# A change to a kernel

A Trainium2 kernel in raw Bass for eight cores. Each change is traced through the code before it is run; then its result is given, and at the end why.

## The reference

~~~python
import jax, jax.numpy as jnp
from jax import lax
import numpy as np
D_MODEL = 1024
BATCH = 8
SEQ = 4096
DEPTH = 4
N_META = 16
N_MIXERS = 3
D_FF = 2816
NORMS_PER_LAYER = 6
RMS_EPS = 1e-6
CONV_WIDTH = 3
GLA_HEADS = 4
GLA_DK = D_MODEL // 2
GLA_DV = D_MODEL
GLA_HK = GLA_DK // GLA_HEADS
GLA_HV = GLA_DV // GLA_HEADS
GLA_RANK = 16
GLA_GATE_NORMALIZER = 16.0
GLA_CHUNK = 64
GLA_IN = 2 * GLA_DK + 2 * GLA_DV + GLA_RANK
SB_HEADS = 16
SB_HEAD_DIM = D_MODEL // SB_HEADS
SB_BLOCK = 128
N_A = (DEPTH + 2) // 3
N_B = (DEPTH + 1) // 3
N_C = DEPTH // 3
kernel_name = 'hybrid_conv_gla_stickbreaking_macaron'
def rmsnorm(x, g):
    xf = x.astype(jnp.float32)
    xf = xf * lax.rsqrt(jnp.mean(xf * xf, axis=-1, keepdims=True) + RMS_EPS)
    return (xf * g.astype(jnp.float32)).astype(x.dtype)
def swiglu(x, w_in, w_out):
    gate, up = jnp.split(x @ w_in, 2, axis=-1)
    return (jax.nn.silu(gate) * up) @ w_out
def short_conv_mixer(x, w_in, conv_w, w_out):
    L = x.shape[1]
    b, c, h = jnp.split(x @ w_in, 3, axis=-1)
    u = c * h
    up = jnp.pad(u, ((0, 0), (CONV_WIDTH - 1, 0), (0, 0)))
    conv = sum(conv_w[tap] * up[:, tap:tap + L] for tap in range(CONV_WIDTH))
    return (b * conv) @ w_out
def gla_mixer(x, w_in, w_gate_up, b_gate, norm_g, w_out):
    Bsz, L, _ = x.shape
    f32 = jnp.float32
    q, k, v, g, a = jnp.split(x @ w_in, [GLA_DK, 2 * GLA_DK, 2 * GLA_DK + GLA_DV, 2 * GLA_DK + 2 * GLA_DV], axis=-1)
    log_a = jax.nn.log_sigmoid((a @ w_gate_up + b_gate).astype(f32)) / GLA_GATE_NORMALIZER
    pad = GLA_CHUNK - N_META
    padf = lambda t: jnp.pad(t.astype(f32), ((0, 0), (pad, 0), (0, 0)))
    q, k, v, log_a = padf(q) * (GLA_HK ** -0.5), padf(k), padf(v), padf(log_a)
    n_chunks = (L + pad) // GLA_CHUNK
    def chunked(t, hd):
        return t.reshape(Bsz, n_chunks, GLA_CHUNK, GLA_HEADS, hd).transpose(1, 0, 3, 2, 4)
    qc, kc, vc = chunked(q, GLA_HK), chunked(k, GLA_HK), chunked(v, GLA_HV)
    bc = jnp.cumsum(chunked(log_a, GLA_HK), axis=3)
    causal = jnp.tril(jnp.ones((GLA_CHUNK, GLA_CHUNK), bool))[:, :, None]
    def step(S, inp):
        qi, ki, vi, bi = inp
        diff = bi[:, :, :, None, :] - bi[:, :, None, :, :]
        decay = jnp.exp(jnp.where(causal, diff, -jnp.inf))
        att = jnp.einsum('bhtd,bhsd,bhtsd->bhts', qi, ki, decay)
        o = jnp.einsum('bhts,bhsv->bhtv', att, vi) + jnp.einsum('bhtd,bhdv->bhtv', qi * jnp.exp(bi), S)
        b_last = bi[:, :, -1:, :]
        S = jnp.exp(b_last[:, :, 0, :, None]) * S + jnp.einsum('bhsd,bhsv->bhdv', ki * jnp.exp(b_last - bi), vi)
        return S, o
    S0 = jnp.zeros((Bsz, GLA_HEADS, GLA_HK, GLA_HV), f32)
    _, o = lax.scan(step, S0, (qc, kc, vc, bc))
    o = o.transpose(1, 0, 3, 2, 4).reshape(Bsz, n_chunks * GLA_CHUNK, GLA_HEADS, GLA_HV)[:, pad:]
    o = rmsnorm(o, norm_g).reshape(Bsz, L, GLA_DV).astype(x.dtype)
    return (o * jax.nn.silu(g)) @ w_out
def stick_breaking_mixer(x, w_in, w_out):
    Bsz, L, _ = x.shape
    f32 = jnp.float32
    q, k, v = jnp.split(x @ w_in, 3, axis=-1)
    heads = lambda t: t.reshape(Bsz, L, SB_HEADS, SB_HEAD_DIM).transpose(0, 2, 1, 3)
    q = heads(q).astype(f32) * (SB_HEAD_DIM ** -0.5)
    k, v = heads(k).astype(f32), heads(v)
    bounds = [(0, N_META)] + [(N_META + i * SB_BLOCK, N_META + (i + 1) * SB_BLOCK)
                              for i in range((L - N_META) // SB_BLOCK)]
    outs = []
    for t0, t1 in bounds:
        z = jnp.einsum('bhtd,bhsd->bhts', q[:, :, t0:t1], k[:, :, :t1])
        strict = jnp.arange(t1)[None, :] < jnp.arange(t0, t1)[:, None]
        log_1m = jnp.where(strict, jax.nn.log_sigmoid(-z), 0.0)
        tail = lax.cumsum(log_1m, axis=3, reverse=True) - log_1m
        w = jnp.where(strict, jnp.exp(jax.nn.log_sigmoid(z) + tail), 0.0)
        outs.append(jnp.einsum('bhts,bhsd->bhtd', w.astype(v.dtype), v[:, :, :t1]))
    o = jnp.concatenate(outs, axis=2).transpose(0, 2, 1, 3).reshape(Bsz, L, D_MODEL)
    return o @ w_out
def setup_inputs(seed: int = 0) -> dict:
    key = jax.random.key(seed)
    ks = jax.random.split(key, 16)
    f32 = jnp.float32
    nrm = lambda kk, shape, fan_in: jax.random.normal(kk, shape, f32) * (fan_in ** -0.5)
    return {
        'x': jax.random.normal(ks[0], (BATCH, SEQ, D_MODEL), f32),
        'meta_tokens': jax.random.normal(ks[1], (N_META, D_MODEL), f32),
        'norm_gains': 1.0 + 0.05 * jax.random.normal(ks[2], (DEPTH, NORMS_PER_LAYER, D_MODEL), f32),
        'ffn_w_in': nrm(ks[3], (DEPTH, 2, D_MODEL, 2 * D_FF), D_MODEL),
        'ffn_w_out': nrm(ks[4], (DEPTH, 2, D_FF, D_MODEL), D_FF),
        'conv_w_in': nrm(ks[5], (N_A, D_MODEL, 3 * D_MODEL), D_MODEL),
        'conv_w': nrm(ks[6], (N_A, CONV_WIDTH, D_MODEL), CONV_WIDTH),
        'conv_w_out': nrm(ks[7], (N_A, D_MODEL, D_MODEL), D_MODEL),
        'gla_w_in': nrm(ks[8], (N_B, D_MODEL, GLA_IN), D_MODEL),
        'gla_w_gate_up': nrm(ks[9], (N_B, GLA_RANK, GLA_DK), GLA_RANK),
        'gla_b_gate': 0.1 * jax.random.normal(ks[10], (N_B, GLA_DK), f32),
        'gla_norm': 1.0 + 0.05 * jax.random.normal(ks[11], (N_B, GLA_HV), f32),
        'gla_w_out': nrm(ks[12], (N_B, GLA_DV, D_MODEL), GLA_DV),
        'sb_w_in': nrm(ks[13], (N_C, D_MODEL, 3 * D_MODEL), D_MODEL),
        'sb_w_out': nrm(ks[14], (N_C, D_MODEL, D_MODEL), D_MODEL),
    }
def reference(x, meta_tokens, norm_gains, ffn_w_in, ffn_w_out, conv_w_in, conv_w, conv_w_out,
              gla_w_in, gla_w_gate_up, gla_b_gate, gla_norm, gla_w_out, sb_w_in, sb_w_out):
    Bsz = x.shape[0]
    meta = jnp.broadcast_to(meta_tokens[None].astype(x.dtype), (Bsz, N_META, D_MODEL))
    h = jnp.concatenate([meta, x], axis=1)
    for i in range(DEPTH):
        g = norm_gains[i]
        h = h + 0.5 * rmsnorm(swiglu(rmsnorm(h, g[0]), ffn_w_in[i, 0], ffn_w_out[i, 0]), g[1])
        kind, j = i % N_MIXERS, i // N_MIXERS
        u = rmsnorm(h, g[2])
        if kind == 0:
            m = short_conv_mixer(u, conv_w_in[j], conv_w[j], conv_w_out[j])
        elif kind == 1:
            m = gla_mixer(u, gla_w_in[j], gla_w_gate_up[j], gla_b_gate[j], gla_norm[j], gla_w_out[j])
        else:
            m = stick_breaking_mixer(u, sb_w_in[j], sb_w_out[j])
        h = h + rmsnorm(m, g[3])
        h = h + 0.5 * rmsnorm(swiglu(rmsnorm(h, g[4]), ffn_w_in[i, 1], ffn_w_out[i, 1]), g[5])
    return h[:, N_META:]
~~~

## The kernel

This version passes the check below. Parts that the changes do not touch are left out, as marked.

~~~python
# ... lines 1 to 3 stand in the diff
import concourse.mybir as mybir
from concourse.bass_utils import run_bass_kernel_spmd
F32 = mybir.dt.float32
BF16 = mybir.dt.bfloat16
ALU = mybir.AluOpType
AF = mybir.ActivationFunctionType
D = 1024
DFF = 2816
NMETA = 16
# ... lines 13 to 21 stand in the diff
        self.rd = []
# ... lines 23 to 28 stand in the diff
class Graph:
    def __init__(self, nc):
        self.nc = nc
        self.ops = []
# ... lines 33 to 38 stand in the diff
        o.eng = eng
        o.calls = calls
        o.seq = len(self.ops)
        o.key = self.pos if self.key is None else self.key
        if self.key is None and eng in ("act", "dve", "pool"):
            o.key -= self.BONUS
        o.dur = dur
        o.lat = lat
        o.nbytes = nbytes
        o.buf = buf
        o.waited = False
        deps = set()
        for b in r:
            deps.update(b.w)
        for b in w:
            if b.w or b.rd:
                b.prev = b.w + b.rd
            deps.update(b.prev)
            b.w = [o]
            b.rd = []
        for b in wp:
            if b.rd:
                b.prev = b.w + b.rd
                b.w = []
                b.rd = []
            deps.update(b.prev)
            b.w.append(o)
        for b in r:
            b.rd.append(o)
        deps.discard(o)
        if after is not None:
            deps.add(after)
        o.deps = deps
        self.ops.append(o)
# ... lines 73 to 90 stand in the diff
    def schedule(self):
        ops = self.ops
# ... lines 93 to 101 left out
        free = {e: 0.0 for e in ENGS}
        dmafree = 0.0
# ... lines 104 to 108 left out
        while len(order) < n:
# ... lines 110 to 121 left out
            while f and f[0][0] <= t:
                _, k, s = heapq.heappop(f)
                heapq.heappush(av[e], (k, s))
            _, s = heapq.heappop(av[e])
# ... lines 126 to 133 stand in the diff
                o.fin = t + o.dur + o.lat
            order.append(o)
# ... lines 136 to 148 left out
    def emit(self):
# ... lines 150 to 153 left out
        for e in ENGS[:4]:
            esem[e] = len(sems)
            sems.append(nc.alloc_semaphore("e_" + e))
        bufsem = {}
        for o in order:
            if o.eng == "sp" and o.buf.sem is None:
                o.buf.sem = len(sems)
                sems.append(nc.alloc_semaphore("d_%s_%d" % (o.buf.name, len(sems))))
# ... lines 162 to 165 left out
        for o in order:
# ... lines 167 to 169 left out
            for d in o.deps:
                if d.eng == "pe" and e == "pe":
                    continue
                s, v = (d.buf.sem, d.val) if d.eng == "sp" else (esem[d.eng], d.val)
# ... lines 174 to 187 left out
            waits.append(out)
# ... lines 189 to 203 left out
        for o, ws in zip(order, waits):
            eng = E[o.eng]
            tg = [(sems[s], d.val if d.eng == "sp" else d.cnt) for s, d in ws]
# ... lines 207 to 214 left out
            if o.eng == "sp":
                ins.then_inc(sems[o.buf.sem], 16)
            elif o.waited:
                ins.then_inc(sems[esem[o.eng]], 1)
        last = {}
        for o in order:
            if o.eng == "sp":
                last[o.buf.sem] = o.val
# ... lines 223 to 227 left out
def build(L, phases=None, plan_only=False):
    NP = L + NMETA
    NT = L // 512
# ... lines 231 to 234 left out
        return nc.dram_tensor(name, list(shape), F32, kind="ExternalInput").ap()
    x_d = din("x", (L, D))
    meta_d = din("meta_tokens", (NMETA, D))
    gains_d = din("norm_gains", (4, 6, D))
# ... lines 239 to 251 left out
    KINDS = []
# ... lines 253 to 257 left out
    def idram(name, shape, dt=BF16):
        return nc.dram_tensor(name, list(shape), dt, kind="Internal").ap()
# ... lines 260 to 263 left out
        T = Tile()
        T.t = t
        T.t0 = 512 * t
        T.n = 512 if t < NT - 1 else 528
        T.blocks = [(i, 128 * i, 128) for i in range(4)]
        T.splits = [(0, 512)]
        T.chains = [(T.t0, 256), (T.t0 + 256, 256)]
# ... lines 271 to 275 left out
    NB = 4 * NT + 1
    NKB = 2 * NT + 1
    h_d = idram("h_scr", [NB, 128, D], F32)
# ... lines 279 to 284 stand in the diff
        if off is None:
            off = cur[0]
# ... lines 287 to 293 stand in the diff
    identf = full(at("identf", (32, 32), F32))
    Ub = full(at("Ub", (128, 128), BF16))
# ... lines 296 to 299 left out
    stt = full(at("stt", (128, 64), F32))
    halo = full(at("halo", (128, 2, 8, 2), F32))
# ... lines 302 to 308 stand in the diff
    hid = full(at("hid", (128, 22, 528), BF16))
# ... lines 310 to 316 stand in the diff
        cur[0] = X0
    region()
# ... lines 319 to 330 stand in the diff
    kg = [full(at("kg%d" % i, (128, 4, 128), BF16)) for i in range(2)]
    kdT = full(at("kdT", (128, 4, 128), BF16))
    kd = [full(at("kd%d" % i, (128, 512), BF16)) for i in range(2)]
    vsb = [full(at("vsb%d" % i, (128, D), BF16)) for i in range(2)]
    sgm = full(at("sgm", (128, D), F32))
    sgt = [full(at("sgt%d" % i, (128, D), F32)) for i in range(2)]
# ... lines 337 to 342 stand in the diff
    tt = [full(at("tt%d" % i, (128, 512), F32)) for i in range(2)]
# ... lines 344 to 352 stand in the diff
    cB = Buf("const")
    gcB = Buf("gcol")
# ... lines 355 to 361 stand in the diff
    hidB = [[Buf("hid%d" % m), Buf("hid%d" % m)] for m in range(22)]
# ... lines 363 to 369 stand in the diff
    stgB = [Buf("stg%d" % i) for i in range(2)]
    hid2B = [[Buf("hid2_%d" % m), Buf("hid2_%d" % m)] for m in range(22)]
    cvoB = [Buf("cvo%d" % i) for i in range(2)]
    convBufs = stgB + cvoB + [x for y in hid2B for x in y]
    wguB, aB, m01B, kdTB, sgmB, ogB = Buf("wgu"), Buf("a"), Buf("m01"), Buf("kdT"), Buf("sgm"), Buf("og")
    SstB = [Buf("Sst") for _ in range(4)]
    SbfB = [[Buf("Sbf") for _ in range(4)] for _ in range(2)]
# ... lines 377 to 385 stand in the diff
        rr[name] = i
        return i % n
    def pe(mms, r, w):
        calls = []
        dur = 0.0
        for kind, a, b, c, st, sp in mms:
            N = int(np.prod(a.shape[1:]))
            if kind == "T":
                calls.append(("transpose", dict(out=a, in_=b, identity=c)))
                dur += 90.0
            else:
                calls.append(("matmul", dict(out=a, lhsT=b, rhs=c, start=st, stop=sp, skip_group_check=True)))
                dur += max(N / 2.4 + 3.0, 90.0)
        return g.op("pe", calls, r=r, w=w, dur=dur, lat=60.0)
    def nfree(ap):
        return int(np.prod(ap.shape[1:]))
    def act(out, in_, func, r, w, wp=(), bias=None, scale=None, accum=None):
        kw = dict(out=out, in_=in_, func=func)
        ex = 0.0
        if bias is not None:
            kw["bias"] = bias
            if not isinstance(bias, float):
                ex = 93.0
        if scale is not None:
            kw["scale"] = scale
        if accum is not None:
            kw["accum_out"] = accum
        if accum is not None:
            ex += 190.0
        return g.op("act", [("activation", kw)], r=r, w=w, wp=wp, dur=nfree(in_) / 1.2 + 60 + ex, lat=130.0)
    def acopy(out, in_, r, w, wp=(), mul=None):
        c = ("copy", dict(out=out, in_=in_)) if mul is None else ("mul", dict(out=out, in_=in_, mul=mul))
        return g.op("act", [c], r=r, w=w, wp=wp, dur=nfree(in_) / 1.2 + 60, lat=180.0)
    def dve(m, r, w, wp=(), n=512, fast=1, extra=0.0, **kw):
        return g.op("dve", [(m, kw)], r=r, w=w, wp=wp, dur=(n / fast + 110) / 0.96 + extra, lat=40.0)
    def pool(m, r, w, wp=(), n=512, rate=2.9, extra=0.0, **kw):
        return g.op("pool", [(m, kw)], r=r, w=w, wp=wp, dur=n * rate + 100 + extra, lat=70.0)
    def dma(out, in_, buf, r=(), w=(), wp=(), after=None):
        nb = int(np.prod(in_.shape)) * mybir.dt.size(in_.dtype)
        nb = max(nb, int(np.prod(out.shape)) * mybir.dt.size(out.dtype))
        return g.op("sp", [("dma_start", dict(out=out, in_=in_))], r=r, w=w, wp=wp, dur=350.0, nbytes=nb, buf=buf, after=after)
    ps = dict(n=8, p=0)
    def bank1():
        i = ps["p"] % ps["n"]
        ps["p"] += 1
        return bank(i), bankB[i]
    def bank2():
        if ps["p"] % 2:
            ps["p"] += 1
        i = ps["p"] % ps["n"]
        ps["p"] += 2
        return pp[i // 2][:, :], [bankB[i], bankB[i + 1]]
# ... lines 438 to 498 left out
    def convert(p, u, engs, dst=None):
# ... lines 500 to 502 left out
        aft = g.lastpe if own else None
# ... lines 504 to 549 left out
    def res_load(dd, db, i):
        if id(db[i]) in rescache:
            s = rescache[id(db[i])]
            return wres[:, s, :], wresB[s]
        s = rot("wres", 24)
# ... lines 555 to 561 stand in the diff
        if p != FIRST:
            return [(h_d[gb, 0:nb, :], 0, nb)], [hB[gb]]
        lo = T.t0 + off
# ... lines 565 to 584 stand in the diff
        k = rot("xn", 2)
        if nb == 128:
            pool("tensor_scalar", [hinB[i], rsB], [xnB[k]], n=1024, rate=1.0, extra=130.0, out=xn[k], in0=hin[i],
                 scalar1=rs, scalar2=1.0, op0=ALU.mult, op1=ALU.mult)
        else:
# ... lines 590 to 617 stand in the diff
            s = grow_ph.index(p)
            rr["grow"] = s
        else:
# ... lines 621 to 638 stand in the diff
                                     in0=hres[i][0:nb, :], in1=tmp[k][0:nb, :], op=ALU.add)
        gb = 4 * T.t + b
        if p != LAST:
            dma(h_d[gb, 0:nb, :], hres[i][0:nb, :], hresB[i], r=[hresB[i]], w=[hB[gb]])
        else:
            lo = T.t0 + off
            a = NMETA if lo == 0 else 0
            dma(out_d[lo + a - NMETA:lo + nb - NMETA, :], hres[i][a:nb, :], hresB[i], r=[hresB[i]], w=[hB[gb]])
    def hb(m, off, n, hB_=None):
        hB_ = hidB if hB_ is None else hB_
        r = []
        if off < 256:
            r.append(hB_[m][0])
        if off + n > 256:
# ... lines 653 to 662 stand in the diff
                mm = []
                for k in range(k0, min(K, k0 + step)):
                    for c in range(2):
                        mm.append(("M", py[0:nb, 512 * c:512 * c + 512], hd[:, k, off:off + nb], wl[k][0][:, 512 * c:512 * c + 512], k == 0, k == K - 1))
                rb = []
                for k in range(k0, min(K, k0 + step)):
                    rb += hb(k, off, nb, hdB) + [wl[k][1]]
# ... lines 670 to 676 stand in the diff
        for q in range(2):
            pe([("M", dst, wap[:, k, 0:m], xs(k), k == 0, k == 7) for k in range(4 * q, 4 * q + 4)], r=[wB] + xB, w=[dB])
    def xB_of(job, c0, n, slot=None):
        bl = (job.T if slot in (None, job.slot) else job.T2).blocks
        return [xnTB[job.slot if slot is None else slot][b] for b, off, nb in bl if off < c0 + n and off + nb > c0]
    def ffn_body(job):
        p, T, s = job.p, job.T, job.slot
        w = weights[p]
        first = p == phases[0] and T.t == 0
        pend = {}
        wl = []
        def get(i):
            if not first:
                return ring_load(w, i)
            if i not in pend:
                a = rot("ring", 8)
                b = rot("ring", 8)
                assert b == a + 1
                u = i // 2
                convert(p, ("in", ffn_in_d[KINDS[p][1], KINDS[p][2]], u), ("dve", "pool", "act"), (ring[:, a:a + 2, :], [ringB[a], ringB[b]]))
                for q, z in ((2 * u, a), (2 * u + 1, b)):
                    pend[q] = (ring[:, z, :].rearrange("p (k n) -> p k n", k=8), ringB[z])
            return pend.pop(i)
        def getres(k):
            if not first:
                return res_load(w.cout, w.coutB, k)
            if ("o", k) not in pend:
                a = rot("wres", 24)
                b = rot("wres", 24)
                assert b == a + 1
                u = [u for u in w.units if u[0] == "row" and u[2] == k // 2][0]
                convert(p, u, ("dve", "pool", "act"), (wres[:, a:a + 2, :], [wresB[a], wresB[b]]))
                rescache[id(w.coutB[k])], rescache[id(w.coutB[k + 1])] = a, b
                pend[("o", k)] = (wres[:, a, :], wresB[a])
                pend[("o", k + 1)] = (wres[:, b, :], wresB[b])
            return pend.pop(("o", k))
        for m in range(22):
# ... lines 714 to 716 left out
            elif not first:
                wu, wuB = get(22 + m)
            else:
# ... lines 720 to 725 stand in the diff
                xs = lambda k: xnT[s][:, k, c0:c0 + n]
# ... lines 727 to 734 left out
                dve("tensor_tensor", [pgB, sgB[i]], [sgB[i]], n=n, out=z, in0=pg[:, 0:n], in1=z, op=ALU.mult)
# ... lines 736 to 742 stand in the diff
        p, T, s = job.p, job.T, job.slot
        w = weights[p]
        ci = 24 + 3 * (KINDS[p][1] // 3)
        hi = KINDS[p][1] // 3
        if T.t == 0:
            pool("memset", [], haloB[hi], n=16, ap=halo[:, hi, :, :], constant=0.0)
        wl = []
# ... lines 750 to 778 left out
        for _ in out_proj(job, 8, wl):
# ... lines 780 to 806 left out
    def gla_body(job):
        p, T, s = job.p, job.T, job.slot
# ... lines 809 to 812 left out
        gr, grB = get_grow(p)
# ... lines 814 to 877 left out
        def mid(b, off, nb):
# ... lines 879 to 893 left out
            pe([("M", pS[:, 256 * h:256 * h + 256], kd[i][0:nb, 128 * h:128 * h + 128], vsb[i][0:nb, 256 * h:256 * h + 256], True, True)
                for h in range(4)], r=[kdB[i], vsbB[i]], w=pSB)
            for h in range(4):
                dve("scalar_tensor_tensor", [SstB[h], eqB[i], pSB[h // 2]], [SstB[h]], n=256, out=Sst[:, h, :], in0=Sst[:, h, :],
# ... lines 898 to 910 stand in the diff
            pt, ptB = bank1()
            ptv = pt.bitcast(BF16).rearrange("p (c t) -> p c t", c=8)
            pe([("T", ptv[:, c, 0:nb], og[0:nb, 128 * c:128 * c + 128], ident[0:nb, 0:nb], 0, 0) for c in range(8)], r=[ogB, cB], w=[ptB])
# ... lines 914 to 921 left out
        bl = T.blocks
# ... lines 923 to 932 left out
    sbx = {}
    def sb_setup():
# ... lines 935 to 947 stand in the diff
        p, T, s = job.p, job.T, job.slot
# ... lines 949 to 976 left out
        for kb, o, npr in kbs_of(T):
            for par in range(2):
# ... lines 979 to 990 left out
                dma(sbx["V"][:, 0:npr, kb, par, :].rearrange("h p f -> p h f"), vv.rearrange("p (h f) -> p h f", h=8), hidB[m][0], r=vB,
                    wp=[sbx["VB"][h][T.t] for h in range(8)])
    def sbo_body(job):
        p, T = job.p, job.T
        w = weights[p]
# ... lines 996 to 1002 stand in the diff
        items = []
        for q0, n in T.chains:
            kmax = (q0 + n - 1) // 256
# ... lines 1006 to 1008 left out
        N = len(items)
# ... lines 1010 to 1013 left out
        AV, AVB = bank(7), bankB[7]
        st = {}
        for i, (q0, n, hp, kb, kmax) in enumerate(items):
            key = k0 + (k1 - k0) * i / N
            while g.pos < key and not sbx.get("flush"):
                yield
            g.key = key
            first, last = kb == kmax, kb == 0
            npr = 128 if kb < 2 * NT else TAIL // 2
# ... lines 1023 to 1032 stand in the diff
                for a, z, wh in ((0, 64, 0), (64, 128, 1)):
                    if kb == 2 * NT:
# ... lines 1035 to 1062 left out
            ti = rot("tt", 2)
            t2 = tt[ti][0:npr, 0:2 * n]
            pool("tensor_tensor", [eeB[ei]], [ttB[ti]], n=2 * n, out=t2.rearrange("p (h n) -> p h n", h=2), in0=e4[:, :, 0, :], in1=e4[:, :, 1, :], op=ALU.add)
# ... lines 1066 to 1088 stand in the diff
    def mmc(n):
        return n / 2.4 + 3
    def job(p, t, part=None):
        jb = Job()
        jb.p, jb.T, jb.part, jb.T2, jb.slot = p, tiles[t], part, None, 0
        kind = KINDS[p][0]
# ... lines 1095 to 1101 stand in the diff
            jb.est, jb.body = 192 * f + 8 * o + tr, conv_body
        elif kind == "gla":
            jb.est, jb.body = 72 * f + 24 * o + tr + len(T.blocks) * 5000, gla_body
# ... lines 1105 to 1108 left out
        jb.pre = part != "O"
        jb.name = (p, t, part)
        return jb
    seq = []
# ... lines 1113 to 1115 left out
        seq = [job(p, t) for p in phases for t in range(NT)]
    else:
        i = phases.index(SB)
        zp = phases[i - 1] if i > 0 else None
        for p in phases[:max(i - 1, 0)]:
            seq += [job(p, t) for t in range(NT)]
        after = phases[i + 1:]
# ... lines 1123 to 1131 left out
        def plan(rho):
            st2 = []
            pos = 0.0
            waited = 0.0
# ... lines 1136 to 1142 stand in the diff
                    if a0[t] is None and bdone[t] is not None and (t == 0 or a1[t - 1] is not None):
                        a0[t] = max(bdone[t], a1[t - 1] if t else 0.0)
                        a1[t] = a0[t] + rho * wts[t]
                cand = []
                hold = NT >= 3 and odone[NT - 1] is None
# ... lines 1148 to 1164 stand in the diff
                    c = min(urgent)
                elif work:
# ... lines 1167 to 1169 left out
                _, _, t, k, _ = c
# ... lines 1171 to 1174 left out
                elif k == "O":
                    jb = job(SB, t, "O")
                    if pos < a1[t]:
                        waited += a1[t] - pos
# ... lines 1179 to 1184 left out
                if k == "Z":
                    zdone[t] = pos
                elif k == "B":
# ... lines 1188 to 1203 stand in the diff
        for jb in st2:
            if jb.part == "O":
                obeg[jb.T.t] = pos
            pos += jb.est
            if jb.part == "B":
                bend[jb.T.t] = pos
        att_win = []
# ... lines 1211 to 1217 stand in the diff
        a_, b_ = seq[i], seq[i + 1]
        if a_ is sbfirst:
# ... lines 1220 to 1238 left out
    pr, prB = hres[0], hresB[0]
# ... lines 1240 to 1243 left out
        pb, pB = bank1()
# ... lines 1245 to 1254 left out
    for i, jb in enumerate(seq):
# ... lines 1256 to 1259 left out
    def need_units(p):
        for q, u in [x for x in bg if x[0] <= p]:
            bg.remove((q, u))
# ... lines 1263 to 1270 stand in the diff
    def run_threads():
        while threads:
# ... lines 1273 to 1281 left out
    g.hook = run_threads
    for i, jb in enumerate(seq):
# ... lines 1284 to 1308 left out
        for _ in jb.body(jb):
# ... lines 1310 to 1312 left out
        if i + 1 < len(seq) and seq[i + 1].pre:
            for _ in pre_gen(seq[i + 1]) if pcur[0] is None else pcur[1]:
                pass
            pcur = [None, None]
        if glap is not None and jb.p == glap and jb.T.t == NT - 1:
            bgpos[0] = g.pos
        if jb.part == "B":
            t = jb.T.t
            s, e = (x + sbx["pos0"] for x in att_win[t])
            threads.append((t, attention(jb.T, s, e)))
    g.info = info
    g.schedule()
    g.emit()
    build.graph = g
    return nc
_CACHE = {}
def kernel(**inputs):
    x = np.ascontiguousarray(inputs["x"], dtype=np.float32)
    B, L, _ = x.shape
    key = (L, 12)
    if key not in _CACHE:
# ... lines 1334 to 1343 left out
~~~

## The check

Each version is built for the chip and then run in the instruction-level simulator with its race detector on. The run must end, and the outputs must be finite and agree with the reference within bounds. A version can fail by a data race, a semaphore race, a deadlock, NaN or inf, wrong values, a read of memory that it has not written, or a refusal by the build. The simulator fills memory that was never written with NaN and refuses most reads of bytes that still belong to an earlier tile. The race detector takes semaphore waits and drains, with what follows from them, as order. Queue order serves between TensorE's matmuls and transposes, except in the row-tile case below; on another engine it does not order a compute instruction's write after an earlier compute instruction's read, whatever the distance. It also counts as data races, when nothing orders them, two engines on one PSUM bank and 32-partition quadrant, reads included; two matmuls from different row tiles of one tiling mode into one bank and quadrant; and two Pool instructions in which different Q7 cores both read or both write the same 16 partitions, the cores being counted from each operand's start partition. A wait on an engine's compute instruction covers its earlier compute instructions. Most reads of SBUF or PSUM bytes last written under another tensor's name are refused, padding included.

## Change 1, to the kernel above

~~~diff
--- before.py
+++ after.py
@@ -1,3 +1,4 @@
+import bisect
 import heapq
 import numpy as np
 import concourse.bass as bass
@@ -13,9 +14,13 @@
 EPS = 1e-6
 TAIL = 16
 GLA_ORDER = "TMFO"
+LATE = (5000.0, 6000.0, 9000.0)
+AEND = 16e3
+AHEAD = 25e3
+PL = dict(z=400e3, b=250e3, o=15e3, c=20e3, thru=0, hold=0, rho=0.92)
 ENGS = ("pe", "act", "dve", "pool", "sp")
 class Buf:
-    __slots__ = ("name", "w", "rd", "prev", "sem", "ndma")
+    __slots__ = ("name", "w", "rd", "prev", "sem", "ndma", "lo", "hi")
     def __init__(self, name):
         self.name = name
         self.w = []
@@ -23,6 +28,8 @@
         self.prev = []
         self.sem = None
         self.ndma = 0
+        self.lo = 0
+        self.hi = 1 << 30
 class Op:
     __slots__ = ("eng", "calls", "deps", "key", "seq", "dur", "lat", "nbytes", "buf", "val", "succ", "ndep",
                  "ready", "start", "fin", "idx", "snap", "cnt", "waited")
@@ -33,6 +40,8 @@
         self.pos = 0.0
         self.key = None
         self.lastpe = None
+        self.mainpos = []
+        self.mainpe = []
         self.hook = None
     def op(self, eng, calls, r=(), w=(), wp=(), dur=100.0, lat=60.0, nbytes=0, buf=None, after=None):
         o = Op()
@@ -73,18 +82,23 @@
         if eng == "pe" and self.key is None:
             self.pos += dur
             self.lastpe = o
+            self.mainpos.append(self.pos)
+            self.mainpe.append(o)
             if self.hook is not None:
                 self.hook()
         return o
+    def ago(self, d):
+        i = bisect.bisect_left(self.mainpos, self.pos - d)
+        return self.mainpe[i] if i < len(self.mainpe) and self.pos > d else None
     def alias(self, new, old):
-        prev = []
-        for b in old:
-            prev += b.w + b.rd if (b.w or b.rd) else b.prev
-        prev = list(dict.fromkeys(prev))
         for b in new:
+            prev = []
+            for a in old:
+                if a.lo < b.hi and b.lo < a.hi:
+                    prev += a.w + a.rd if (a.w or a.rd) else a.prev
             b.w = []
             b.rd = []
-            b.prev = prev
+            b.prev = list(dict.fromkeys(prev))
     XLAT = {"pe": 150.0, "act": 80.0, "dve": 80.0, "pool": 80.0, "sp": 60.0}
     SLACK = 0.0
     BONUS = 0.0
@@ -126,8 +140,8 @@
             o = ops[s]
             o.start = t
             if e == "sp":
-                free[e] = t + 350.0
-                dmafree = max(dmafree, t + 350.0) + o.nbytes / 300.0
+                free[e] = t + o.dur
+                dmafree = max(dmafree, t + o.dur) + o.nbytes / 300.0
                 o.fin = dmafree + 1900.0
             else:
                 free[e] = t + o.dur
@@ -279,6 +293,7 @@
     hB = [Buf("h%d" % i) for i in range(NB)]
     base = (nc.sbuf_base + 63) // 64 * 64
     cur = [base]
+    span = {}
     def at(name, shape, dt, off=None):
         f = int(np.prod(shape[1:])) * mybir.dt.size(dt)
         f = (f + 31) // 32 * 32
@@ -287,7 +302,12 @@
             cur[0] += f
             assert cur[0] <= nc.sbuf_usable_end, (name, cur[0])
         t = nc.alloc_sbuf_tensor_at(name, list(shape), dt, offset=off)
+        span[name] = (off, off + f)
         return t
+    def bind(bufs, *names):
+        for b in bufs:
+            b.lo = min(span[n][0] for n in names)
+            b.hi = max(span[n][1] for n in names)
     def full(t):
         return t[tuple(slice(None) for _ in t.shape)]
     ident = full(at("ident", (128, 128), BF16))
@@ -302,7 +322,7 @@
     grow = [full(at("grow%d" % i, (128, D), F32)) for i in range(2)]
     ring = full(at("ring", (128, 8, 1024), BF16))
     wres = full(at("wres", (128, 24, 1024), BF16))
-    hin = [full(at("hin%d" % i, (128, D), F32)) for i in range(2)]
+    hin_ = [full(at("hin%d" % i, (128, D), F32)) for i in range(2)]
     hres = [full(at("hres%d" % i, (128, D), F32)) for i in range(2)]
     xn = [full(at("xn%d" % i, (128, D), BF16)) for i in range(2)]
     xnT = [full(at("xnT%d" % i, (128, 8, 528), BF16)) for i in range(2)]
@@ -310,7 +330,7 @@
     sg = [full(at("sg%d" % i, (128, 528), F32)) for i in range(4)]
     ux = [full(at("ux%d" % i, (128, 530), F32)) for i in range(2)]
     tmp = [full(at("tmp%d" % i, (128, D), F32)) for i in range(2)]
-    junk = [full(at("junk%d" % i, (128, D), BF16)) for i in range(2)]
+    junk = [full(at("junk", (128, D), BF16))]
     X0 = cur[0]
     XEND = nc.sbuf_usable_end
     def region():
@@ -319,12 +339,10 @@
     stg = [full(at("stg%d" % i, (128, 2048), F32)) for i in range(2)]
     hid2 = full(at("hid2", (128, 22, 528), BF16))
     cvo = [full(at("cvo%d" % i, (128, 2, 1024), BF16)) for i in range(2)]
+    conv_end = cur[0]
     region()
-    wgu = full(at("wgu", (32, 512), BF16))
-    a_aug = full(at("a_aug", (32, 528), BF16))
     Sst = full(at("Sst", (128, 4, 256), F32))
     Sbf = [full(at("Sbf%d" % i, (128, 4, 256), BF16)) for i in range(2)]
-    m01 = full(at("m01", (128, 4, 128), BF16))
     Lg = [full(at("Lg%d" % i, (128, 512), BF16)) for i in range(2)]
     eq = [full(at("eq%d" % i, (128, 4, 128), F32)) for i in range(2)]
     qg = [full(at("qg%d" % i, (128, 4, 128), BF16)) for i in range(2)]
@@ -337,6 +355,10 @@
     attT = [full(at("attT%d" % i, (128, 512), BF16)) for i in range(2)]
     og = full(at("og", (128, D), BF16))
     ogT = [full(at("ogT%d" % i, (128, 8, 128), BF16)) for i in range(2)]
+    cur[0] = max(cur[0], conv_end)
+    wgu = full(at("wgu", (32, 512), BF16))
+    a_aug = full(at("a_aug", (32, 528), BF16))
+    m01 = full(at("m01", (128, 4, 128), BF16))
     region()
     NE = 3
     ee = [full(at("ee%d" % i, (128, 1024), F32)) for i in range(NE)]
@@ -344,9 +366,10 @@
     La = [full(at("La%d" % i, (128, 512), BF16)) for i in range(2)]
     Ga = [full(at("Ga%d" % i, (128, 512), F32)) for i in range(2)]
     wa = [full(at("wa%d" % i, (128, 1024), BF16)) for i in range(2)]
-    kv = [full(at("kv%d" % i, (128, 3, 4, 256), BF16)) for i in range(3)]
+    NKV = 5
+    kv = [full(at("kv%d" % i, (128, 3, 2, 256), BF16)) for i in range(NKV)]
     qa = [full(at("qa%d" % i, (128, 256), BF16)) for i in range(2)]
-    oa = [full(at("oa%d" % i, (128, 256), BF16)) for i in range(2)]
+    oT = full(at("oT", (128, 8, 528), BF16))
     pp = [nc.alloc_psum_tensor("pp%d" % i, [128, 1024], F32) for i in range(4)]
     def bank(i):
         return pp[i // 2][:, (i % 2) * 512:(i % 2) * 512 + 512]
@@ -355,7 +378,7 @@
     growB = [Buf("grow") for _ in range(2)]
     ringB = [Buf("ring%d" % i) for i in range(8)]
     wresB = [Buf("wres%d" % i) for i in range(24)]
-    hinB = [Buf("hin") for _ in range(2)]
+    hin_B = [Buf("hin") for _ in range(2)]
     hresB = [Buf("hres") for _ in range(2)]
     xnB = [Buf("xn") for _ in range(2)]
     xnTB = [[Buf("xnT") for _ in range(5)] for _ in range(2)]
@@ -363,7 +386,7 @@
     sgB = [Buf("sg") for _ in range(4)]
     uxB = [Buf("ux") for _ in range(2)]
     tmpB = [Buf("tmp") for _ in range(2)]
-    junkB = [Buf("junk") for _ in range(2)]
+    junkB = [Buf("junk")]
     haloB = [[Buf("halo") for _ in range(8)] for _ in range(2)]
     sttB = [Buf("st") for _ in range(64)]
     bankB = [Buf("bank%d" % i) for i in range(8)]
@@ -377,9 +400,25 @@
     LgB, eqB, qgB, kgB, kdB, vsbB, sgtB, attTB, ogTB = [[Buf("gl") for _ in range(2)] for _ in range(9)]
     glaBufs = [wguB, aB, m01B, kdTB, sgmB, ogB] + SstB + SbfB[0] + SbfB[1] + LgB + eqB + qgB + kgB + kdB + vsbB + sgtB + attTB + ogTB
     eeB = [Buf("ee") for _ in range(NE)]
-    ttB, LaB, GaB, waB, qaB, oaB = [[Buf("at") for _ in range(2)] for _ in range(6)]
-    kvB = [Buf("kv") for _ in range(3)]
-    attBufs = eeB + ttB + LaB + GaB + waB + qaB + oaB + kvB
+    ttB, LaB, GaB, waB, qaB = [[Buf("at") for _ in range(2)] for _ in range(5)]
+    oTB = [Buf("oT") for _ in range(8)]
+    kvB = [Buf("kv") for _ in range(NKV)]
+    for i in range(2):
+        bind([stgB[i]], "stg%d" % i)
+        bind([cvoB[i]], "cvo%d" % i)
+        for nm, bs in (("Lg", LgB), ("eq", eqB), ("qg", qgB), ("kg", kgB), ("kd", kdB), ("vsb", vsbB), ("sgt", sgtB), ("attT", attTB), ("ogT", ogTB),
+                       ("tt", ttB), ("La", LaB), ("Ga", GaB), ("wa", waB), ("qa", qaB)):
+            bind([bs[i]], nm + str(i))
+        bind(SbfB[i], "Sbf%d" % i)
+    bind([x for y in hid2B for x in y], "hid2")
+    for nm, bs in (("wgu", [wguB]), ("a_aug", [aB]), ("m01", [m01B]), ("kdT", [kdTB]), ("sgm", [sgmB]), ("og", [ogB]), ("Sst", SstB)):
+        bind(bs, nm)
+    for i in range(NE):
+        bind([eeB[i]], "ee%d" % i)
+    for i in range(NKV):
+        bind([kvB[i]], "kv%d" % i)
+    bind(oTB, "oT")
+    attBufs = eeB + ttB + LaB + GaB + waB + qaB + oTB + kvB
     rr = {}
     def rot(name, n):
         i = rr.get(name, -1) + 1
@@ -555,7 +594,7 @@
         for k in [k for k, v in rescache.items() if v == s]:
             del rescache[k]
         rescache[id(db[i])] = s
-        dma(wres[:, s, :], dd[i], wresB[s], r=[db[i]], w=[wresB[s]])
+        dma(wres[:, s, :], dd[i], wresB[s], r=[db[i]], w=[wresB[s]], after=g.ago(AHEAD))
         return wres[:, s, :], wresB[s]
     def h_src(p, T, b, off, nb):
         gb = 4 * T.t + b
@@ -565,20 +604,24 @@
         if lo == 0:
             return [(meta_d[:, :], 0, NMETA), (x_d[0:nb - NMETA, :], NMETA, nb)], []
         return [(x_d[lo - NMETA:lo - NMETA + nb, :], 0, nb)], []
-    def h_load(p, T, b, off, nb, dst, dB):
+    def h_load(p, T, b, off, nb, dst, dB, after=None):
         ps_, rb = h_src(p, T, b, off, nb)
         for src, a, z in ps_:
-            dma(dst[a:z, :], src, dB, r=rb, wp=[dB])
+            dma(dst[a:z, :], src, dB, r=rb, wp=[dB], after=after)
     def rstd_of(ss, ssB, nb, c, eps_col):
         l1, l1B = col()
         act(l1[0:nb], ss[0:nb], AF.Ln, [ssB, cB], [l1B], scale=c, bias=cst[0:nb, eps_col:eps_col + 1])
         l2, l2B = col()
         act(l2[0:nb], l1[0:nb], AF.Exp, [l1B], [l2B], scale=-0.5)
         return l2, l2B
-    def pre_stats(p, T, b, off, nb):
+    def pre_stats(p, T, b, off, nb, spare=False):
         i = rot("hin", 2)
+        if spare and rot("spare", 4) > 1:
+            hin, hinB = tmp, tmpB
+        else:
+            hin, hinB = hin_, hin_B
         h_load(p, T, b, off, nb, hin[i], hinB[i])
-        j = rot("junk", 2)
+        j = rot("junk", 1)
         ss, ssB = col()
         act(junk[j][0:nb, :], hin[i][0:nb, :], AF.Square, [hinB[i]], [junkB[j], ssB], accum=ss[0:nb])
         rs, rsB = rstd_of(ss, ssB, nb, 1.0 / D, 0)
@@ -590,28 +633,29 @@
             dve("tensor_scalar", [hinB[i], rsB], [xnB[k]], n=1024, out=xn[k][0:nb, :], in0=hin[i][0:nb, :],
                 scalar1=rs[0:nb], scalar2=None, op0=ALU.mult)
         return k
-    def pre_T(slot, b, off, nb, k):
-        pb, pB = (bank(5), bankB[5]) if ps["n"] == 4 else bank1()
-        pv = pb.bitcast(BF16).rearrange("p (c t) -> p c t", c=8)
-        hook, g.hook = g.hook, None
-        pe([("T", pv[:, c, 0:nb], xn[k][0:nb, 128 * c:128 * c + 128], ident[0:nb, 0:nb], 0, 0) for c in range(8)],
-           r=[xnB[k], cB], w=[pB])
-        o = xnT[slot][:, :, off:off + nb]
-        if b % 2:
-            acopy(o, pv[:, :, 0:nb], [pB], [xnTB[slot][b]])
-        else:
-            dve("tensor_copy", [pB], [xnTB[slot][b]], n=8 * nb, out=o, in_=pv[:, :, 0:nb])
-        g.hook = hook
+    def pre_T(slot, b, off, nb, k, on_pe=False):
+        if on_pe:
+            pb, pB = bank1()
+            pv = pb.bitcast(BF16).rearrange("p (c t) -> p c t", c=8)
+            pe([("T", pv[:, c, 0:nb], xn[k][0:nb, 128 * c:128 * c + 128], ident[0:nb, 0:nb], 0, 0) for c in range(8)], r=[xnB[k], cB], w=[pB])
+            o = xnT[slot][:, :, off:off + nb]
+            if b % 2:
+                acopy(o, pv[:, :, 0:nb], [pB], [xnTB[slot][b]])
+            else:
+                dve("tensor_copy", [pB], [xnTB[slot][b]], n=8 * nb, out=o, in_=pv[:, :, 0:nb])
+            return
+        g.op("sp", [("dma_start_transpose", dict(out=xnT[slot][:, :, off:off + nb], in_=xn[k][0:nb, :]))], r=[xnB[k]], w=[xnTB[slot][b]],
+             dur=2000.0, nbytes=4096 * nb, buf=xnTB[slot][b])
     def pre_gen(job):
         p, T, slot = job.p, job.T, job.slot
         bl = [(T, slot) + x for x in T.blocks]
         if job.T2 is not None:
             bl += [(job.T2, 1 - slot) + x for x in job.T2.blocks]
         for i in range(0, len(bl), 2):
-            ks = [pre_stats(p, T, b, off, nb) for T, _, b, off, nb in bl[i:i + 2]]
+            ks = [pre_stats(p, T, b, off, nb, job is seq[0]) for T, _, b, off, nb in bl[i:i + 2]]
             yield
             for (_, sl, b, off, nb), k in zip(bl[i:i + 2], ks):
-                pre_T(sl, b, off, nb, k)
+                pre_T(sl, b, off, nb, k, job is seq[0])
     grow_ph = [None, None]
     def get_grow(p):
         if p in grow_ph:
@@ -621,18 +665,17 @@
             s = rot("grow", 2)
             grow_ph[s] = p
             n = weights[p].post
-            dma(grow[s], gains_d[n // 6, n % 6:n % 6 + 1, :].partition_broadcast(128), growB[s], w=[growB[s]])
+            dma(grow[s], gains_d[n // 6, n % 6:n % 6 + 1, :].partition_broadcast(128), growB[s], w=[growB[s]], after=g.lastpe)
         return grow[s], growB[s]
-    def post(p, T, b, off, nb, py, pyB, gr, grB):
+    def post(p, T, b, off, nb, py, pyB, gr, grB, after=None):
         w = weights[p]
         hf = w.half
         i = rot("hres", 2)
-        h_load(p, T, b, off, nb, hres[i], hresB[i])
-        j = rot("junk", 2)
+        h_load(p, T, b, off, nb, hres[i], hresB[i], after)
+        k = rot("tmp", 2)
         ss, ssB = col()
-        act(junk[j][0:nb, :], py[0:nb, :], AF.Square, pyB, [junkB[j], ssB], accum=ss[0:nb])
+        act(tmp[k].bitcast(BF16)[0:nb, 0:D], py[0:nb, :], AF.Square, pyB, [tmpB[k], ssB], accum=ss[0:nb])
         rs, rsB = rstd_of(ss, ssB, nb, (4.0 if hf else 1.0) / D, 1 if hf else 0)
-        k = rot("tmp", 2)
         dve("scalar_tensor_tensor", pyB + [rsB, grB], [tmpB[k]], n=1024, out=tmp[k][0:nb, :], in0=py[0:nb, :], scalar=rs[0:nb],
             in1=gr[0:nb, :], op0=ALU.mult, op1=ALU.mult)
         (pool if nb == 128 else dve)("tensor_tensor", [tmpB[k], hresB[i]], [hresB[i]], n=1024, **({"rate": 2.4} if nb == 128 else {}), out=hres[i][0:nb, :],
@@ -653,10 +696,24 @@
             r.append(hB_[m][1])
         return r
     def parts_of(job):
+        if job.part == "O":
+            return [(job.T, 0, oT, [[x, x] for x in oTB])]
         return [(job.T, job.slot, hid, hidB)] + ([(job.T2, 1 - job.slot, hid2, hid2B)] if job.T2 is not None else [])
     def out_proj(job, K, wl, hooks=True):
         gr, grB = get_grow(job.p)
-        for T, hd, hdB, b, off, nb in [(T, hd, hdB) + bl for T, _, hd, hdB in parts_of(job) for bl in T.blocks]:
+        bl = [(T, hd, hdB) + bl for T, _, hd, hdB in parts_of(job) for bl in T.blocks]
+        if job is seq[0] and K == 22 and ps["n"] == 8:
+            quad, bl = bl[:4], bl[4:]
+            aft = g.lastpe
+            py4 = [bank2() for _ in quad]
+            for k in range(K):
+                for (T, hd, hdB, b, off, nb), (py, pyB) in zip(quad, py4):
+                    pe([("M", py[0:nb, 512 * c:512 * c + 512], hd[:, k, off:off + nb], wl[k][0][:, 512 * c:512 * c + 512], k == 0, k == K - 1) for c in range(2)],
+                       r=hb(k, off, nb, hdB) + [wl[k][1]], w=pyB)
+            for (T, hd, hdB, b, off, nb), (py, pyB) in zip(quad, py4):
+                post(job.p, T, b, off, nb, py, pyB, gr, grB, aft)
+        for T, hd, hdB, b, off, nb in bl:
+            aft = g.lastpe if job is seq[0] else None
             py, pyB = bank2()
             step = 2
             for k0 in range(0, K, step):
@@ -670,7 +727,7 @@
                 pe(mm, r=rb, w=pyB)
                 if k0 == (K // 3) // 2 * 2 and (b > 0 or K < 22):
                     yield
-            post(job.p, T, b, off, nb, py, pyB, gr, grB)
+            post(job.p, T, b, off, nb, py, pyB, gr, grB, aft)
             if K == 22:
                 bg_run()
     def mm8(dst, dB, wap, wB, xs, xB, m=128):
@@ -720,6 +777,8 @@
                 wu, wuB = pend.pop(22 + m)
             if not first:
                 wl.append(getres(m))
+            elif m % 4 == 3:
+                wl += [getres(len(wl)), getres(len(wl) + 1)]
             for T, s, hd, hdB, c0, n in [q[:4] + sp for q in parts_of(job) for sp in q[0].splits]:
                 pg, pgB = bank1()
                 pu, puB = bank1()
@@ -736,7 +795,7 @@
                 dve("tensor_tensor", [puB, sgB[i]], hb(m, c0, n, hdB), n=n, out=hd[:, m, c0:c0 + n], in0=pu[:, 0:n], in1=z, op=ALU.mult)
             bg_run()
         if first:
-            wl = [getres(k) for k in range(22)]
+            wl += [getres(k) for k in range(len(wl), 22)]
         yield
         yield from out_proj(job, 22, wl)
     def conv_body(job):
@@ -898,13 +957,12 @@
                     scalar=eq[i][:, h, nb - 1:nb], in1=pS[:, 256 * h:256 * h + 256], op0=ALU.mult, op1=ALU.add)
             pool("tensor_copy", SstB, SbfB[1 - i], n=1024, rate=1.0, out=Sbf[1 - i], in_=Sst)
             q4 = [col() for _ in range(4)]
-            j = rot("junk", 2)
             for h in range(4):
-                act(junk[j][0:nb, 256 * h:256 * h + 256], po[0:nb, 256 * h:256 * h + 256], AF.Square, [poB[h // 2]], [q4[h][1]], [junkB[j]], accum=q4[h][0][0:nb])
+                act(og[0:nb, 256 * h:256 * h + 256], po[0:nb, 256 * h:256 * h + 256], AF.Square, [poB[h // 2]], [q4[h][1]], [ogB], accum=q4[h][0][0:nb])
             rs = [rstd_of(q4[h][0], q4[h][1], nb, 1.0 / 256, 0) for h in range(4)]
             for h in range(4):
                 cs = slice(256 * h, 256 * h + 256)
-                dve("scalar_tensor_tensor", [poB[h // 2], rs[h][1], sgtB[i]], [], [ogB], n=256, out=og[0:nb, cs], in0=po[0:nb, cs],
+                dve("scalar_tensor_tensor", [poB[h // 2], rs[h][1], sgtB[i]] + ([ogB] if h == 0 else []), [], [ogB], n=256, out=og[0:nb, cs], in0=po[0:nb, cs],
                     scalar=rs[h][0][0:nb], in1=sgt[i][0:nb, cs], op0=ALU.mult, op1=ALU.mult)
         def back_t(b, off, nb):
             i = blk[b]
@@ -935,13 +993,12 @@
         sbx["K"] = idram("sb_k", [8, 128, NKB, 256])
         sbx["V"] = idram("sb_v", [8, 128, NKB, 2, 128])
         sbx["Q"] = idram("sb_q", [8, 128, NP])
-        sbx["O"] = idram("sb_o", [8, 128, NP])
-        for nm in "KQOV":
+        for nm in "KQV":
             sbx[nm + "B"] = [[Buf("sb" + nm) for _ in range(NT)] for _ in range(8)]
         g.alias(attBufs, convBufs)
-        for i in range(3):
-            dve("memset", [], [], [kvB[i]], n=1024, ap=kv[i][64:128, 0, :, :], constant=0.0)
-            dve("memset", [], [], [kvB[i]], n=1024, ap=kv[i][0:64, 1, :, :], constant=0.0)
+        for i in range(NKV):
+            dve("memset", [], [], [kvB[i]], n=512, ap=kv[i][64:128, 0, :, :], constant=0.0)
+            dve("memset", [], [], [kvB[i]], n=512, ap=kv[i][0:64, 1, :, :], constant=0.0)
     def kbs_of(T):
         return [(2 * T.t + i, 256 * i, 128) for i in range(2)] + ([(2 * NT, 512, TAIL // 2)] if T.n > 512 else [])
     def sbq_body(job):
@@ -996,7 +1053,6 @@
         wl = []
         for c in range(8):
             wl.append(res_load(w.cout, w.coutB, c))
-            dma(hid[:, c, 0:T.n], sbx["O"][c, :, T.t0:T.t0 + T.n], hidB[c][0], r=[sbx["OB"][c][T.t]], w=hidB[c])
         yield
         yield from out_proj(job, 8, wl)
     def attention(T, k0, k1):
@@ -1023,10 +1079,10 @@
             if first:
                 qi = rot("qa", 2)
                 dma(qa[qi][:, 0:n], sbx["Q"][hp, :, q0:q0 + n], qaB[qi], r=[sbx["QB"][hp][T.t]], w=[qaB[qi]])
-            if first or kb % 4 == 3:
-                b0 = kb // 4 * 4
+            if first or kb % 2 == 1:
+                b0 = kb // 2 * 2
                 nk = kb - b0 + 1
-                vi = rot("kv", 3)
+                vi = rot("kv", NKV)
                 ts = sorted(set(min(k // 2, NT - 1) for k in range(b0, kb + 1)))
                 kr = [sbx["KB"][hp][t] for t in ts]
                 vr = [sbx["VB"][hp][t] for t in ts]
@@ -1066,23 +1122,28 @@
             li = rot("La", 2)
             l2 = La[li][0:npr, 0:2 * n]
             act(l2, t2, AF.Ln, [ttB[ti]], [LaB[li]], bias=1.0)
+            g.key = key + LATE[0]
             pe([("M", S[:, 0:2 * n], Ub[0:npr, :], l2, first, True)], r=[LaB[li], cB], w=[SB])
+            g.key = key
             gi = rot("Ga", 2)
             g2 = Ga[gi][0:npr, 0:2 * n]
             act(g2, S[0:npr, 0:2 * n], AF.Exp, [SB], [GaB[gi]], scale=-1.0)
             if not last:
+                g.key = key + LATE[1]
                 pe([("M", S[:, 0:2 * n], Vb[0:npr, :], l2, False, True)], r=[LaB[li], cB], w=[SB])
+                g.key = key
             wi = rot("wa", 2)
             w4 = wa[wi][0:npr, 0:4 * n].rearrange("p (a h n) -> p a h n", a=2, h=2)
             gb_ = g2.rearrange("p (h n) -> p h n", h=2).unsqueeze(1).broadcast_to([npr, 2, 2, n])
             dve("tensor_tensor", [eeB[ei], GaB[gi]], [waB[wi]], n=4 * n, extra=270.0, out=w4, in0=e4.rearrange("p h a n -> p a h n"), in1=gb_, op=ALU.mult)
+            g.key = key + LATE[2]
             pe([("M", AV[:, 0:2 * n], K[0:npr, 2, kl, 128 * par:128 * par + 128], wa[wi][0:npr, 2 * n * par:2 * n * par + 2 * n],
                  first and par == 0, last and par == 1) for par in range(2)], r=[kvB[vi], waB[wi]], w=[AVB])
+            g.key = key
             if last:
-                oi = rot("oa", 2)
-                dve("tensor_copy", [AVB], [], [oaB[oi]], n=n, out=oa[oi][0:64, 0:n], in_=AV[0:64, 0:n])
-                dve("tensor_copy", [AVB], [], [oaB[oi]], n=n, out=oa[oi][64:128, 0:n], in_=AV[64:128, n:2 * n])
-                dma(sbx["O"][hp, :, q0:q0 + n], oa[oi][:, 0:n], oaB[oi], r=[oaB[oi]], wp=[sbx["OB"][hp][T.t]])
+                o = q0 - T.t0
+                dve("tensor_copy", [AVB], [], [oTB[hp]], n=n, out=oT[0:64, hp, o:o + n], in_=AV[0:64, 0:n])
+                dve("tensor_copy", [AVB], [], [oTB[hp]], n=n, out=oT[64:128, hp, o:o + n], in_=AV[64:128, n:2 * n])
             g.key = None
     class Job:
         pass
@@ -1095,7 +1156,7 @@
         T = tiles[t]
         f = sum(mmc(n) for _, n in T.splits)
         o = len(T.blocks) * 2 * mmc(512)
-        tr = len(T.blocks) * 720.0
+        tr = 0.0
         if kind == "ffn":
             jb.est, jb.body = 352 * f + 22 * o + tr, ffn_body
         elif kind == "conv":
@@ -1136,7 +1197,7 @@
             zdone, bdone, odone = [None] * NT, [None] * NT, [None] * NT
             prog = [0] * NT
             a0, a1 = [None] * NT, [None] * NT
-            lastn = None
+            lastn = []
             total = NT * (1 + (zp is not None) + 1 + len(after))
             while len(st2) < total:
                 for t in range(NT):
@@ -1148,17 +1209,17 @@
                 for t in range(NT):
                     need = 0.0 if t == 0 else 1e12 if a1[t - 1] is None else a1[t - 1]
                     if zp is not None and zdone[t] is None and all(zdone[u] is not None for u in range(t)):
-                        cand.append((need - 400e3, 2, t, "Z", None))
+                        cand.append((need - PL['z'], 2, t, "Z", None))
                     if bdone[t] is None and (zp is None or zdone[t] is not None) and all(bdone[u] is not None for u in range(t)):
-                        cand.append((need - 250e3, 1, t, "B", (zp, t, None)))
+                        cand.append((need - PL['b'], 1, t, "B", (zp, t, None)))
                     if odone[t] is None and a1[t] is not None and all(odone[u] is not None for u in range(t)):
-                        cand.append((a1[t] + 15e3, 0, t, "O", None))
+                        cand.append((a1[t] + PL['o'], 0, t, "O", None))
                     if odone[t] is not None and prog[t] < len(after) and (
                             t == 0 or KINDS[after[prog[t]]][0] != "conv" or prog[t - 1] > prog[t]):
                         pr = (SB, t, "O") if prog[t] == 0 else (after[prog[t] - 1], t, None)
-                        if not (hold and t == NT - 2 and prog[t] > 0):
-                            cand.append((a1[t] + 20e3, 3, t, "C", pr))
-                ok = [c for c in cand if c[4] != lastn or c[4] is None]
+                        if not (hold and t == NT - 2 and prog[t] >= PL['hold']):
+                            cand.append((a1[t] + PL['c'], 3, t, "C", pr))
+                ok = [c for c in cand if c[4] not in lastn or c[4] is None]
                 urgent = [c for c in ok if c[3] in "ZBO" and c[0] <= pos]
                 work = [c for c in ok if c[3] == "C"]
                 if urgent:
@@ -1188,16 +1249,19 @@
                     bdone[t] = pos
                 elif k == "O":
                     odone[t] = pos
-                lastn = jb.name
+                lastn = [jb.name] + (lastn if k == "O" and PL["thru"] else [])
                 st2.append(jb)
             return waited, st2
         rho = max(lin - tail - head, 0.3 * lin) / sum(wts)
-        for _ in range(60):
+        if PL['rho']:
+            rho *= PL['rho']
+        for _ in range(1 if PL['rho'] else 60):
             waited, st2 = plan(rho)
             if waited < 20e3:
                 break
             rho *= 0.99
         sbfirst = st2[0]
+        build.rho = rho
         seq += st2
         pos = 0.0
         bend, obeg = [0.0] * NT, [0.0] * NT
@@ -1211,7 +1275,7 @@
         e = 0.0
         for t in range(NT):
             s_ = max(bend[t], e)
-            e = max(obeg[t] - 20e3, s_ + 10e3)
+            e = max(obeg[t] - AEND, s_ + 10e3)
             att_win.append((s_, e))
     i = 0
     while NT > 2 and i + 1 < len(seq) and (sbfirst is None or seq[i + 1] is not sbfirst):
@@ -1263,8 +1327,10 @@
             convert(q, u, (("pool",), ("dve",))[rot("bge", 2)])
     bgpos[0] = seq[0].est * 0.7
     bgpos[1] = (s1len - bgpos[0]) / (len(bg) + 6) if bg else 1e9
-    for _ in pre_gen(seq[0]):
-        pass
+    for i, _ in enumerate(pre_gen(seq[0])):
+        if i == 1:
+            g.key = g.pos + 1.0
+    g.key = None
     info = []
     threads = []
     pcur = [None, None]
~~~

### Trace

1. The hunks, in order.
   - Constants `LATE`, `AEND`, `AHEAD`, `PL`; `Buf` gains `lo`/`hi`; `Graph` gains `ago`.
   - `alias` now filters by byte span; SP cost uses `o.dur`.
   - Buffers: `hin` becomes `hin_`, `junk` goes from two to one, `wgu`/`a_aug`/`m01` move past `conv_end`, kv goes from 3 slots of 4 key blocks to 5 slots of 2, and `oa` plus the DRAM scratch O become the SBUF tensor `oT`.
   - `pre_stats` may land x in `tmp`; `pre_T` uses a transposing DMA except for `seq[0]`.
   - `post` squares into `tmp`; GLA squares into `og`.
   - `out_proj` gets a four-block path over all eight banks; `getres` is called earlier in the first job.
   - Attention gets late keys for three matmuls and writes `oT`.
   - The planner and the attention windows change.

2. Space, in bytes per partition.
   - conv is 16384 + 23232 + 8192 = 47808.
   - GLA without the three moved tensors is 46080, so they start at 47808 and end at 47808 + 1024 + 1056 + 1024 = 50912.
   - attention is ee 12288, tt 4096, La 2048, Ga 4096, wa 4096, kv 5 × 3072 = 15360, qa 1024, oT 8448: 51456.
   - The old maximum was GLA at 46080 + 3104 = 49184. Growth is 2272 and `junk` returns 2048, so the net is +224.
   - Printed tensors from `grow` to `junk` sum to 157312; with 51456 that is 208768. The Trainium skill's SBUF page gives about 208 KiB usable, 212992, leaving 4224. The small constants printed take 1024. Four lines are left out and the base is not printed, so the sum stays incomplete; +224 is unlikely to exceed it.

3. Does span filtering lose an order?
   - `oT` covers 43008 to 51456, over `cvo` and over `wgu`, `a_aug`, `m01`. `g.alias(attBufs, convBufs)` names only conv buffers, which end at 47808. So `oTB` carries no direct edge to the last readers of `m01` or `wgu`.
   - The write of `oT` is a DVE copy that waits on the AV matmul. That waits on `waB` from DVE, which derives from `ttB` from Pool and `LaB` from ACT.
   - Those instructions come far after the GLA phase on each engine, since phases before `zp` run on all tiles first. A wait on an engine's compute instruction covers its earlier compute instructions, so the chain through semaphores reaches the old readers. Ordered.

4. Is `dma_start_transpose` legal?
   - Input `xn[k][0:nb, :]` is bf16 with nb 128 or 16, a multiple of 16. The destination is SBUF, offsets are multiples of 256 bytes, and a row of `xnT` is 1056 = 33 × 32, so 32-byte alignment holds.
   - The Trainium skill's DMA page requires 2-byte elements, HWDGE and one transposing stream. Every transpose goes through `"sp"`, so there is one stream.
   - Each `xnTB[slot][b]` owns its semaphore, and its next transpose waits on readers through `w=`. Closed.

5. Could one completion semaphore be met by two DMAs in flight? For spare loads in `tmp`, block 0 needs two DMAs (meta and x), but `spare` counts 0, 1, 2, 3 and `> 1` sends only blocks 2 and 3 to `tmp`, one DMA each. Blocks 0 and 1 use `hin_` as before.

6. `post`: Square writes `tmp[k].bitcast(BF16)[0:nb, 0:D]` with `w=[tmpB[k], ssB]`; the following DVE op lists `tmpB[k]` as a write, so it depends on the Square. The values are overwritten before use.

7. `og` as scratch.
   - Four ACT ops append to `ogB.w`. DVE h=0 lists `ogB` as read, so it depends on all four, then appends itself to `w` and to `rd`.
   - h=1 finds `rd`, moves everything to `prev`, and so waits on h=0. h=2 and h=3 depend on the same `prev`.
   - The transposes see `w` = h=1..3, and h=1 implies h=0. Only PE-to-PE dependencies are skipped in `emit`, so DVE waits on itself. Closed.

8. The four-block path.
   - `bank2` four times with `n == 8` gives pairs 0/1 to 6/7. Each pair has `k == 0` as start and 22 accumulations, and no second group opens in a bank.
   - `getres` is called at m = 3, 7, 11, 15, 19 with `len(wl)` and `len(wl)+1`, both evaluated before the append: 0/1, 2/3, up to 8/9. The tail loop starts at 10.

9. kv of two blocks.
   - kmax = 16: `first` loads b0 = 16, nk = 1; kb = 15 loads 14 and 15; kb = 1 loads 0 and 1. kmax = 4: loads 4, then 3 loads 2 and 3. Every kb is covered.
   - The line computing `kl` is left out. All five slots get both zero halves.

10. Late keys: they move only the heap key; the AV, S and La edges stay in `deps`, so an AV matmul cannot pass its `wa`. The schedule is topological, so no cycle appears.

11. `oT` is single. Can attention of tile t+1 write it before O of tile t is recorded?
    - Window t+1 starts at `max(bend[t+1], obeg[t] - 16e3, s_ + 10e3)`, with `s_` the start of window t. The first `oT` write is at item kmax = 2(t+1), head 0, columns 0 to 255 (0 to 175 in the last tile).
    - O takes about 8 × 4 × 2 × 216 ns = 13.8 µs. Block 1 reads head 0 about 4 µs in, so a safe write comes about 20 µs or more after a window start at `obeg - 16`.
    - t = 0: after Z(1), B(1) is barred by `lastn`, so O(0) can precede B(1), and the window starts after O(0). t = 1: B(2) may end just as O(1) starts; item 4 at near 3 µs each falls after the reads of columns 0 to 255.
    - t = 2: item 6 at 2.4 to 3.3 µs is 14 to 20 µs, close to the edge. t = 4: 10 items give 24 µs or more, which clears it.
    - The choice among `work`, the values of `lin`, `head` and `tail`, and the bodies of `run_threads` and of the main loop are left out, so the t = 2 position is not fixed by printed lines. A miss would be tracked by `oTB` and so give wrong values, not a race.

12. Forecast. Operand legality, aliasing and counts close. The riskiest new access is the write to `oT[0:64, hp, o:o + n]` by the next tile's attention. What keeps it behind O's reads is the window line `e = max(obeg[t] - AEND, s_ + 10e3)` with the first write 2(t+1) items later. The margin is thin at one tile. A pass is somewhat more likely; wrong values are the main alternative.

Verdict before the run: it passes the check (chance of passing: 57 in 100).

### Result

The version gave wrong values.

~~~text
output 0 (8, 4096, 1024): relative error 1.296e-01 (under 2e-2 is asked for); farthest at (7, 114, 246): -0.08319252729415894 for -5.172778606414795
~~~

## Trying a fix

The message puts the farthest value at token 114, h row 130: tile 0, block 1. Step 11 excuses t = 0, saying B(1) is barred. After B(0), however, `lastn` names B(0) and B(1) has `need` of `a1[0] - 250e3`, so B(1) likely precedes O(0). Window 1 then starts at `obeg[0] - AEND`. Tile 1 has kmax = 2: three items, 7 to 10 µs by step 11's rates, and head 0 of `oT` columns 0 to 255 is overwritten before O(0) is recorded. `oTB` faithfully orders the wrong value. The change from per-tile `sbx["O"]` to one `oT` set it off. A repair must record each tile's first write after O of the previous tile. A second `oT` of 8448 bytes does not fit; moving windows trusts estimates, so the gate belongs in `attention`.

~~~diff
--- before.py
+++ after.py
@@ -996,4 +996,5 @@
         for nm in "KQV":
             sbx[nm + "B"] = [[Buf("sb" + nm) for _ in range(NT)] for _ in range(8)]
+        sbx["on"] = 0
         g.alias(attBufs, convBufs)
         for i in range(NKV):
@@ -1056,4 +1057,5 @@
         yield
         yield from out_proj(job, 8, wl)
+        sbx["on"] = T.t + 1
     def attention(T, k0, k1):
         items = []
@@ -1072,5 +1074,5 @@
         for i, (q0, n, hp, kb, kmax) in enumerate(items):
             key = k0 + (k1 - k0) * i / N
-            while g.pos < key and not sbx.get("flush"):
+            while (g.pos < key or (kb == 0 and sbx["on"] < T.t)) and not sbx.get("flush"):
                 yield
             g.key = key
~~~

Only items with kb == 0 write `oT`; each now yields until O of the previous tile has recorded all its reads, and `oTB` then holds the write behind them. Space and semaphores stay the same. Late items keep earlier keys, but dependencies still bind them. The risk is the left-out thread driver: a flush before O(t) that also drains attention t+1 would bypass the gate. The stored t suggests it drains only up to t, so a pass is likely. Chance of passing: 77 in 100.

The patched version passed the check.

The pass confirms that recording the `kb == 0` items after the previous tile's O removes the wrong values. The gate cures the fault. It holds back the recording of those items, and of the items behind them, until the whole O is recorded. The try's "must" is too strong: only the reads of the overwritten columns need precede the copy. The try also misnames a number: `need` of B(1) is `a1[0]`, and `a1[0] - 250e3` is its rank among the candidates. Its start of window 1 at `obeg[0] - AEND` holds only if `bend[1]` and the `s_ + 10e3` of window 0 come no later. The flush's reach was a guess at left-out lines. The patched version was not run on a chip.

## Why change 1 failed

The rule is the code's: `Graph.op` builds dependencies in the order in which ops are recorded. A write recorded before a read is something the read waits for, never the reverse. Before the change each tile's attention wrote its own columns of the DRAM scratch `O`, under its own `sbx["OB"][hp][T.t]`, so an early tile could not touch another's. A chip would be harmed too: the semaphores enforce the wrong order.

The trace in hindsight. Step 11 asked the right question, left t = 2 open, and closed t = 0 and t = 1 without support in the printed lines. For t = 0 it used "can" as "must". Its bar on B(1) after Z(1) overlooks B(0): with a phase `zp`, B(0) has to come first, since O(0) needs `bdone[0]`, and it replaces `lastn`. From then on, once Z(1) is done and is not the job just placed, B(1), at `a1[0] - PL['b']`, is urgent whenever O(0), at `a1[0] + PL['o']`, is, and B(1) ranks before O(0) in `min(urgent)`. What is taken when nothing is urgent stands partly in left-out lines.

For t = 1 it says "item 4 at near 3 µs each falls after the reads". That is 12 µs after the window opens, and it clears the reads only on the assumption that B(2) ends as O(1) starts; for a window that opens at `obeg - 16` it is under the trace's own bound of about 20. No printed line gives 3 µs per item.

Step 12 then named `e = max(obeg[t] - AEND, s_ + 10e3)` as the line that keeps the write behind O's reads. That line is a planned time, not a dependency, and it deliberately allows overlap. The printed removal of `sbx["O"]` and its buffers was the place to ask what would take over their protection; the patched version answers with a condition on recording.

The trace named no second fault, and the passing run showed none.

To carry over. When storage per tile becomes one shared buffer and a generator records its writer by planned position, check that every read of the old tile's bytes is recorded before the write that replaces them. A planned window is not a dependency.
